# A change to a kernel

A Trainium2 kernel in raw Bass. Each change is traced through the code before it is run; then its result is given, and at the end why.

## The inputs

From the reference program:

~~~python
D_MODEL = 1024
BATCH = 1
SEQ = 128
DEPTH = 2
DEC_BATCH = 1
DEC_SEQ = 512
PAST_LEN = 128
GRID_W = 64
RMS_EPS = 1e-6
F32 = jnp.float32
DN_HEADS = 4
DN_DK = 128
DN_DV = 128
DN_W = DN_HEADS * DN_DK
DN_CONV = 5
DN_CHUNK = 64
DA_HEADS = 4
DA_DH = 64
DA_DV = 2 * DA_DH
DA_QK = DA_HEADS * 2 * DA_DH
DA_V = DA_HEADS * DA_DV
Q_BLOCK = 128
ROPE_BASE = 10000.0
HY_W = 512
HY_SHORT = 3
HY_BANDS = 8
HY_EMB = 1 + 2 * HY_BANDS
HY_ORDER = 64
HY_FAST_DECAY = 0.3
HY_SLOW_DECAY = 1.5
HY_TARGET = 1e-2
N_BRANCH = 3
D_FF = ((8 * D_MODEL // 3 + 255) // 256) * 256
COL_SIZES = (DN_W, DN_W, DN_W, 2 * DN_HEADS, 2 * DN_HEADS, DN_W,
             DA_QK, DA_QK, DA_V, 3 * HY_W, N_BRANCH * D_MODEL)
N_IN = sum(COL_SIZES)
kernel_name = 'hybrid_diffusion_deltanet_diffattn_hyena_step'
~~~

The reference program's inputs, by name, type and shape:

~~~text
x_prompt: float32 [1, 128, 1024]
x_sample: float32 [1, 512, 1024]
cache_k: float32 [1, 2, 4, 128, 128]
cache_v: float32 [1, 2, 4, 128, 128]
state_dn: float32 [1, 2, 2, 4, 128, 128]
c: float32 [1, 1024]
c_ctx: float32 [1024]
norm1_g: float32 [2, 1024]
norm2_g: float32 [2, 1024]
w_mod: float32 [2, 1024, 6144]
b_mod: float32 [2, 6144]
w_in: float32 [2, 1024, 8208]
dn_conv_w: float32 [2, 5, 1536]
dn_a_log: float32 [2, 2, 4]
dn_dt_bias: float32 [2, 2, 4]
dn_norm_g: float32 [2, 128]
da_lambda: float32 [2, 4, 64]
da_subln_g: float32 [2, 128]
hy_conv_w: float32 [2, 3, 1536]
hy_conv_b: float32 [2, 1536]
hy_w1: float32 [2, 17, 64]
hy_b1: float32 [2, 64]
hy_freq: float32 [2, 64]
hy_w2: float32 [2, 64, 64]
hy_b2: float32 [2, 64]
hy_w3: float32 [2, 64, 512]
hy_d: float32 [2, 512]
w_br_a: float32 [2, 512, 1024]
w_br_b: float32 [2, 512, 1024]
w_br_c: float32 [2, 512, 1024]
w_out: float32 [2, 1024, 1024]
w_ffn_in: float32 [2, 1024, 5632]
w_ffn_out: float32 [2, 2816, 1024]
final_g: float32 [1024]
~~~

## The kernel

This version passes the check below. Parts that the changes do not touch are left out, as marked.

~~~python
from contextlib import ExitStack
import math
import numpy as np
import concourse.bass as bass
from concourse import mybir
from concourse.alu_op_type import AluOpType as ALU
F32 = mybir.dt.float32
F32R = mybir.dt.float32r
ACT = mybir.ActivationFunctionType
AX_X = mybir.AxisListType.X
P = 128
D = 1024
KC = D // P
DEPTH = 2
NS, NP = 512, 128
NT = NS + NP
NCH = NT // P
H = 4
# ... lines 19 to 22 left out
PADW = 648
# ... lines 24 to 36 left out
FIRST_MOD = 16
PHASE_AT, UNITS, SPLITS = {}, 0, 0
# ... lines 39 to 43 left out
F_GROUPS = [(0, 8), (8, 8), (16, 6)]
def offsets(parts):
    at, out = 0, {}
# ... lines 47 to 62 left out
class Turns:
    def __init__(self, plan):
        total = {}
        self.where = {}
        for phase, times, fills in plan:
# ... lines 68 to 71 left out
            for name, bank in fills:
                b, base, k = self.where[phase, name]
# ... lines 74 to 77 left out
    def at(self, phase, name, layer, step=0):
        bank, base, k, per = self.where[phase, name]
        ahead = FIRST_FILLS if bank == "GP" else 0
        return bank, layer * self.total[bank] + step * per + (ahead + base + k + 1)
# ... lines 82 to 98 left out
    for step in range(4):
# ... lines 100 to 138 left out
        self.sem, self.per = sem, per
    def at(self, step, k):
        return step * self.per + k
def trunk_program(nc, W, PARAMS, CONSTS, ROPES, HYCS, FWD, INV, X, Y, KNEW, VNEW, SNEW):
    ctx = ExitStack()
    with ctx:
# ... lines 145 to 169 left out
        sc = sb("sc", 4352)
# ... lines 171 to 178 left out
        h_a = (tiles_of(room_b, 0, 8), tiles_of(room_b, 8, 4) + tiles_of(room_o, 4, 4))
        h_b = (tiles_of(room_a, 0, 8), tiles_of(room_a, 8, 8))
        h_c = (tiles_of(room_b, 0, 8), tiles_of(room_b, 8, 4) + tiles_of(room_o, 8, 4))
        o_m = (tiles_of(room_b, 0, 4), tiles_of(room_b, 4, 4))
        h_f = (tiles_of(room_o, 0, 8), tiles_of(room_o, 8, 4) + tiles_of(room_b, 0, 4))
        act_f = h_b
        xv = x[:, :].rearrange("p (k t) -> p k t", k=KC)
        hv = h[:, :].rearrange("p (k t) -> p k t", k=KC)
        PA = big[:, 0:16 * PADW].rearrange("p (i t) -> p i t", t=PADW)
# ... lines 188 to 192 left out
        def pr(name, rows=P):
            a, b = PAR[name]
            return par[0:rows, a:b]
# ... lines 196 to 198 left out
        def cut(tensor, at, *shape):
            n = int(np.prod(shape))
            v = tensor[:, at:at + n]
            if len(shape) == 2:
                v = v.rearrange("p (a b) -> p a b", a=shape[0])
            if len(shape) == 3:
                v = v.rearrange("p (a b c) -> p a b c", a=shape[0], b=shape[1])
            return v
# ... lines 207 to 216 left out
        mod_rows = sc[0:2, 1288:1800]
# ... lines 218 to 230 left out
        S = cut(big, PB0 + 7040, 2, P)
# ... lines 232 to 263 left out
        PBq = cut(big, PB0, 9, NT)
        VB = cut(big, PB0 + 8 * NT, NCH, 512)
        rope = sc[:, 0:N_ROPE]
        qall = cut(sc, 1024, NT)
        kall = cut(sc, 1664, 768)
        vall = cut(sc, 2432, 6, P)
        rtmp = cut(sc, 3200, NS)
# ... lines 271 to 277 left out
        hyc = cut(sc, 3072, N_HYC)
# ... lines 279 to 281 left out
        Ys = cut(sc, 0, 6, NS)
        Yp = cut(big, 4 * PADW + N_INV, 2, NS)
        tok = cut(big, 12 * PADW, NCH, 512)
        arg = cut(sc, 0, NT)
        redu = cut(sc, 640, NT)
        hdn = cut(sc, 1280, NT)
        dec = cut(sc, 1920, 512)
        ABSH = [cut(big, PB0 + N_FWD + c * 512, 512) for c in range(NCH)]
        ctmp = cut(sc, 0, CW)
        merged = hv
        sig = cut(big, PB0 + 5120, 4, NT)
        mtmp = cut(sc, 0, 2, NT)
        gsil = cut(big, PB0 + 4 * NT, 2, NT)
        rstd = cut(sc, 3200, NT)
        pair_g = ctx.enter_context(nc.psum_tensor("ps_G01", [P, 1024], F32))
        pair_h = ctx.enter_context(nc.psum_tensor("ps_GPM4", [P, 1024], F32))
        pair0 = ctx.enter_context(nc.psum_tensor("ps_M01", [P, 1024], F32))
        pair1 = ctx.enter_context(nc.psum_tensor("ps_M23", [P, 1024], F32))
# ... lines 300 to 303 left out
        def sem(name):
            return ctx.enter_context(nc.semaphore(name))
        def sig_(name, per):
            return Signal(sem(name), per)
# ... lines 308 to 310 left out
        unit_used = sem("unit_used")
        unit_split = sem("unit_split")
        h_split = sig_("h_split", 4)
        o_split = sem("o_split")
# ... lines 315 to 321 stand in the diff
        hf_hi = sig_("h_ffn_hi_ready", KC)
# ... lines 323 to 328 stand in the diff
        rows_delta = sig_("mod_rows_delta", 2)
# ... lines 330 to 336 left out
        y_stored = sem("y_stored")
# ... lines 338 to 344 stand in the diff
        hnorm = sig_("h_scaled", 2 * KC)
# ... lines 346 to 374 left out
        siluz = sig_("silu_z", 1)
# ... lines 376 to 382 stand in the diff
        neg_max = sig_("neg_max", 10)
# ... lines 384 to 390 stand in the diff
        c_tile = sem("proj_c_tiles")
# ... lines 392 to 401 left out
        gates = sem("gates_ready")
# ... lines 403 to 409 stand in the diff
        y_ready = sem("y_ready")
        block = ctx.enter_context(nc.Block())
        def turn(phase, name, layer, step=0):
            b, n = TURNS.at(phase, name, layer, step)
            return bank[b], filled[b], freed[b], n
        def unit_no(phase, k, layer, step):
            return layer * UNITS + step * len(PHASE_AT[phase][2]) + (FIRST_MOD + PHASE_AT[phase][0] + k)
        def unit_filled(phase, k, layer, step):
            return unit_used, unit_no(phase, k, layer, step) + 1
# ... lines 419 to 425 left out
        def staging(layer, n):
# ... lines 427 to 433 stand in the diff
                sp.dma_start(rv[:, s, :], W[s]).then_inc(landed[s], 16)
            with sp.Fori(1, (FIRST_MOD + DEPTH * UNITS) // RAW) as i:
                for s in range(RAW):
                    sp.wait_ge(unit_used, i * RAW + (s - RAW + 1))
                    sp.dma_start(rv[:, s, :], W[bass.ds(i * RAW + s, 1)].rearrange("a p n -> p (a n)")
                                 ).then_inc(landed[s], 16)
            sp.wait_ge(y_ready, 2)
            sp.dma_start(Y, hv).then_inc(y_stored, 16)
            sp.wait_ge(y_stored, 16)
            sp.wait_ge(state_stored.sem, 16 * DEPTH)
            sp.wait_ge(cache_stored.sem, 32 * DEPTH)
        @block.tensor
        def _(pe):
# ... lines 447 to 457 left out
            def by_parts(ap, w, n0, acts, a, b, chunks=KC, turned=None):
                for k in range(chunks):
                    for i, (wi, ai) in enumerate(((0, 0), (0, 1), (1, 0))):
                        m = pe.matmul(ap, w[wi][:, k, n0:n0 + P], acts[ai][k][:, a:b], start=(k == 0 and i == 0),
# ... lines 462 to 465 left out
            def tile_product(phase, name, t, layer, step, w, n0, acts, chunks=KC):
# ... lines 467 to 469 left out
                by_parts(tile[:, 0:HALF], w, n0, acts, 0, HALF, chunks, fl_a)
                return by_parts(tile[:, HALF:NT], w, n0, acts, HALF, NT, chunks, fl_b)
# ... lines 472 to 475 left out
            def products(phase, prefix, k, layer, step, acts, chunks=KC):
                for t in range(4):
                    w = parts(phase, k + t, layer, step)
                    tile_product(phase, f"{prefix}{t}", t, layer, step, w, 0, acts, chunks).then_inc(unit_used, 1)
            def modulation(k, slot, number):
# ... lines 481 to 484 left out
                m.then_inc(unit_used, 1)
            def mod_units(phase, ks, layer, step):
                per = len(PHASE_AT[phase][2])
                for k in ks:
                    if k % 4 == 0:
                        fill(phase, f"rows{k // 4}", layer, step)
                    n = FIRST_MOD + PHASE_AT[phase][0] + k
# ... lines 492 to 497 left out
            def sum_squares(phase, layer, src, k_count, wait):
                aps, fls = fill(phase, "ss_s", layer)
                app, flp = fill(phase, "ss_p", layer)
                for k in range(k_count):
                    pe.wait_ge(wait.sem, wait.at(layer, (0 if phase == "norm1" else KC) + k + 1))
                    ms = pe.matmul(aps, ones, src[:, k, 0:NS], start=(k == 0), stop=(k == k_count - 1))
                    if k == k_count - 1:
# ... lines 505 to 512 stand in the diff
                    modulation(s, s, 16 * i + 16)
# ... lines 514 to 520 stand in the diff
                ap, fl = fill("ba", "ba", L)
                for c in range(NCH):
                    for k in range(KC):
                        m = pe.matmul(ap[:, c * 16:(c + 1) * 16], hv[:, k, c * P:(c + 1) * P], w_ba[:, k, :],
# ... lines 525 to 528 left out
                with pe.Fori(0, 4) as i:
                    products("A", "t", 0, L, i, h_a)
# ... lines 531 to 548 left out
                with pe.Fori(0, H) as hd:
# ... lines 550 to 564 left out
                    for src, name in zip(kv, ("tok_k", "tok_v")):
                        ap, fl = f(name)
                        for c in range(4):
                            m = pe.transpose(ap[:, c * P:(c + 1) * P], src[:, c * P:(c + 1) * P], ident)
                        m.then_inc(fl, 1)
                    ap, fl = f("tok_p")
                    for i, src in enumerate(kv):
                        m = pe.transpose(ap[:, i * P:(i + 1) * P], src[:, NS + 2:NS + 2 + P], ident)
# ... lines 573 to 675 left out
                for s in range(2):
# ... lines 677 to 690 left out
                    m.then_inc(unit_used, 2)
# ... lines 692 to 698 left out
                with pe.Fori(0, H) as hd:
# ... lines 700 to 712 left out
                    for qb in range(4):
                        for m_ in range(2):
# ... lines 715 to 717 left out
                            pe.matmul(ap, q_, kall[rows, 0:NS], start=True, stop=True).then_inc(fl, 1)
                            ap, fl = f(f"S{m_}_{qb}b")
                            pe.matmul(ap[:, 0:P], q_, kall[rows, NS:NT], start=True, stop=True).then_inc(fl, 1)
# ... lines 721 to 738 left out
                    pe.transpose(ap[:, P:2 * P], kall[:, NT:NT + P], ident).then_inc(fl, 1)
# ... lines 740 to 744 left out
                    pe.matmul(ap[:, 0:P], vall[:, 5, :], aTp, start=True, stop=True).then_inc(fl, 1)
# ... lines 746 to 757 left out
                for (name_s, name_p), wname, rows, src, k in ((("h1_s", "h1_p"), "hy_w1", 17, z_, 0),
# ... lines 759 to 763 left out
                    pe.matmul(ap[0:64, :], pr(wname, rows), src[:, 0:NS], start=True, stop=True).then_inc(fl, 1)
                    ap, fl = fill("hyfil", name_p, L)
                    pe.sem_inc(passed, 1)
                    pe.matmul(ap[0:64, 0:NP], pr(wname, rows), src[:, NS:NT], start=True, stop=True).then_inc(fl, 1)
                pe.wait_ge(sin_done.sem, sin_done.at(L, 2))
                for c in range(NCH):
                    ap, fl = fill("hyfil", f"h3_{c}", L)
                    pe.matmul(ap, hdn[0:64, c * P:(c + 1) * P], pr("hy_w3", 64), start=True, stop=True).then_inc(fl, 1)
# ... lines 772 to 803 left out
                spectra("hydft", "X")
# ... lines 805 to 822 left out
                with pe.Fori(0, 3) as b:
                    for half in range(2):
                        products("mix", f"g{half}_", 6 * half, L, b, h_b)
                        if half == 0:
                            pe.wait_ge(o_split, L * 3 + b + 1)
                        for s in range(2):
                            w = parts("mix", 6 * half + 4 + s, L, b, 256)
                            for t in range(2):
                                m = tile_product("mix", f"b{half}_{2 * s + t}", t, L, b, w, t * P, o_m, 4)
                                if t == 0:
                                    m.then_inc(branch_even, 1)
                            m.then_inc(unit_used, 1)
                pe.wait_ge(m_split.sem, m_split.at(L, 1))
                pe.sem_inc(passed, 1)
                with pe.Fori(0, 2) as i:
                    products("out", "t", 0, L, i, h_b)
                sum_squares("norm2", L, hv, KC, sq_ready)
                pe.wait_ge(hf_split.sem, hf_split.at(L, 1))
                for g, (first, n) in enumerate(F_GROUPS):
                    pe.sem_inc(passed, 1)
                    with pe.Fori(0, n // 2) as i:
                        products(f"f1_{g}", "t", 0, L, i, h_f)
                    pe.wait_ge(act_ready, L * (FT // 2) + ((first + n) // 2))
# ... lines 846 to 852 stand in the diff
                ap, fl, fr, n = turn(phase, name, layer, step)
# ... lines 854 to 858 left out
            def read_tile(phase, name, t, layer, step, unit, dst_s, dst_p, func=ACT.Copy):
                _, fr_b = drained(phase, name + "_b", layer, step, unit)
                _, _, fr_a, _ = turn(phase, name + "_a", layer, step)
                nc.scalar.activation(dst_s, over_banks[t % 2][:, 0:NS], func).then_inc(fr_a, 1)
# ... lines 863 to 869 stand in the diff
            act.drain()
            nc.scalar.activation(cond[:, :], cn("cond"), ACT.Silu).then_inc(cond_ready, 1)
# ... lines 872 to 891 stand in the diff
            def shift(layer, k0, mod_at):
                for k in range(KC):
                    act.wait_ge(hnorm.sem, hnorm.at(layer, k0 + k + 1))
                    nc.scalar.activation(hv[:, k, 0:NS], hv[:, k, 0:NS], ACT.Identity,
                                         bias=modv[:, mod_at + k, 0:1])
# ... lines 897 to 909 stand in the diff
                nc.scalar.activation(beta, bav[:, :, 0:8], ACT.Sigmoid)
# ... lines 911 to 914 left out
                nc.scalar.activation(tmpd, tmpd, ACT.Exp, scale=-1.0)
                nc.scalar.activation(expa, pr("a_log"), ACT.Exp)
# ... lines 917 to 921 left out
                with act.Fori(0, 4) as i:
# ... lines 923 to 938 left out
                def norms(j, reader):
                    ap, fr = reader(("ssq_q", "ssq_k", "ssq_p")[j])
                    if j < 2:
                        nc.scalar.activation(sq[:, j, 0:NS], ap, ACT.Sqrt, bias=epsc[:, 1 - j:2 - j],
                                             scale=float(P) if j == 0 else 1.0).then_inc(fr, 1)
                    else:
                        nc.scalar.activation(sq[:, 0, NS:NT], ap[:, 0:P], ACT.Sqrt, bias=epsc[:, 1:2], scale=float(P))
# ... lines 946 to 951 left out
                with act.Fori(0, H) as hd:
# ... lines 953 to 981 left out
                    copy_rows(mod_rows, rows_delta.sem)
# ... lines 983 to 991 left out
                    for d in range(2):
                        ap, fr = f(["vn_pf", "vn_pb"][d])
                        nc.scalar.activation(vn[:, 2 + d, :], ap[:, 0:P], ACT.Copy,
                                             scale=beta[:, 4, bass.ds(hd + 4 * d, 1)]).then_inc(fr, 1)
# ... lines 996 to 998 left out
                    for step in range(4):
                        for d in range(2):
                            c = step if d == 0 else 3 - step
                            ap, fr = f(f"vn{step}_{'fb'[d]}")
                            nc.scalar.activation(vn[:, d, :], ap[:, 0:P], ACT.Copy,
                                                 scale=beta[:, c, bass.ds(hd + 4 * d, 1)]).then_inc(fr, 1)
# ... lines 1005 to 1007 left out
                        if step == 2:
                            drained("delta", "rows1", L, hd, 7)
                            copy_rows(mod_rows, rows_delta.sem)
# ... lines 1011 to 1014 left out
                    act.drain()
# ... lines 1016 to 1022 stand in the diff
                    for t in range(4):
                        read_tile("B", f"t{t}", t, L, i, t, tiles(PBq, i * 4 + t, 0, NS), tiles(PBq, i * 4 + t, NS, NT))
                for u in range(4):
                    n = FIRST_MOD + PHASE_AT["V"][0] + u
                    act.wait_ge(landed[n % RAW], 16 * (L * (UNITS // RAW) + (n // RAW + 1)))
                    if u < 2:
                        act.wait_ge(unit_used, L * UNITS + (n - u))
# ... lines 1030 to 1032 left out
                for s in range(2):
                    for c in range(3):
                        ap, fr = drained("V", f"c{c}_{s}", L, 0, 2 * s + 1 if c == 2 else None)
                        n = 2 if c < 2 else 1
                        nc.scalar.activation(VB[:, 2 * c:2 * c + n, 2 * s * P:2 * (s + 1) * P],
                                             ap[:, 0:n * 2 * P].rearrange("p (a b) -> p a b", a=n), ACT.Copy).then_inc(fr, 1)
                act.drain()
                act.dma_start(VNEW[bass.ds(L, 1)].rearrange("a p n -> p (a n)"), VB[:, 4, :]
# ... lines 1041 to 1044 left out
                with act.Fori(0, H) as hd:
# ... lines 1046 to 1055 left out
                    for qb in range(5):
                        for m_ in range(2):
                            act.wait_ge(neg_max.sem, neg_max.at(Q, 2 * qb + m_ + 1))
                            if qb < 4:
# ... lines 1060 to 1062 left out
                                nc.scalar.activation(pp[:, qb % 2, m_, :], pair[:, 0:NT], ACT.Exp,
                                                     bias=mx[:, qb % 2, m_:m_ + 1], scale=0.125,
                                                     accum_out=rsum[:, qb % 2, m_:m_ + 1]).then_inc(freed[ba], 1)
                                act.drain().then_inc(freed[bb], 1)
                            else:
                                ap, fr = f(f"S_p{m_}")
                                nc.scalar.activation(pp[:, 0, m_, 0:P], ap[:, 0:P], ACT.Exp,
                                                     bias=mx[:, 0, m_:m_ + 1], scale=0.125,
# ... lines 1071 to 1080 left out
                    copy_rows(mod_rows_b, rows_attn.sem)
# ... lines 1082 to 1085 left out
                    act.drain().then_inc(attn_room, 1)
# ... lines 1087 to 1089 left out
                    nc.scalar.activation(osq[:, 0:NS], ap, ACT.Sqrt, bias=epsc[:, 0:1], scale=1.0 / P).then_inc(fr, 1)
                    ap, fr = f("oss_p")
                    nc.scalar.activation(osq[:, NS:NT], ap[:, 0:P], ACT.Sqrt, bias=epsc[:, 0:1], scale=1.0 / P
                                         ).then_inc(fr, 1)
                    act.drain().then_inc(orms_b.sem, 1)
                act.drain()
# ... lines 1096 to 1102 stand in the diff
                act.wait_ge(pads_zero.sem, pads_zero.at(L, 2))
                act.sem_inc(passed, 1)
                with act.Fori(0, 3) as i:
# ... lines 1106 to 1115 left out
                for c in range(NCH):
                    if c:
                        act.wait_ge(filt_ready.sem, filt_ready.at(L, c))
                    nc.scalar.activation(dec, hyc[:, da:db], ACT.Exp, scale=hyc[:, na + c:na + c + 1])
# ... lines 1120 to 1136 left out
                    nc.scalar.activation(tok[:, 4, j * P:(j + 1) * P], ap[:, 0:P], ACT.Copy).then_inc(fr, 1)
                    act.drain().then_inc(gvtok.sem, 1)
# ... lines 1139 to 1145 stand in the diff
                    act.wait_ge(unit_used, unit_no("mix", 0, L, b))
                    for k in range(4):
                        nc.scalar.activation(o_m[0][k], ov[:, bass.ds(b * 4 + k, 1), :].rearrange("p a t -> p (a t)"),
                                             ACT.Copy).then_inc(om_hi, 1)
                    for half in range(2):
                        B = (L * 3 + b) * 2 + half
                        for t in range(4):
                            if t == 0:
                                act.wait_ge(merge, B * 2 + 2)
                                act.sem_inc(passed, 1)
                            read_tile("mix", f"g{half}_{t}", t, L, b, 6 * half + t, sig[:, t, 0:NS], sig[:, t, NS:NT],
# ... lines 1157 to 1169 stand in the diff
                        I = L * (FT // 2) + i + first // 2
                        act.wait_ge(act_room, I + 1)
# ... lines 1172 to 1175 left out
                        act.wait_ge(act_lin, I + 1)
# ... lines 1177 to 1185 stand in the diff
                ap, fl, fr, n = turn(phase, name, layer, step)
# ... lines 1187 to 1191 left out
            def low_tiles(src, acts, sem_, value, done):
                for k in range(len(src)):
                    dve.wait_ge(sem_, value + k)
                    tt(acts[1][k], src[k], acts[0][k].bitcast(F32), ALU.subtract)
                dve.drain().then_inc(done, 1)
            htiles = [hv[:, k, :] for k in range(KC)]
# ... lines 1198 to 1202 left out
            def tile_product(phase, name, t, layer, step, unit, combine):
# ... lines 1204 to 1206 left out
                    dve.wait_ge(*unit_filled(phase, unit, layer, step))
# ... lines 1208 to 1214 stand in the diff
            dve.memset(epsc[:, 0:1], EPS)
            dve.memset(epsc[:, 1:2], P * EPS)
            for b in BANKS:
                dve.sem_inc(freed[b], 1)
            dve.sem_inc(merge, 2)
            dve.sem_inc(act_room, 1)
# ... lines 1221 to 1227 stand in the diff
            dve.drain()
            with dve.Fori(0, DEPTH) as L:
# ... lines 1230 to 1233 left out
                def gains(i, at, g):
                    stt(gainv[:, i, :, :], modv[:, at:at + KC, :], 1.0,
# ... lines 1236 to 1248 stand in the diff
                for i in range(2):
                    tt(cut(sc, 3840 + 64 * i, 64), lv[:, 2 * i, :], lv[:, 2 * i + 1, :], ALU.mult)
                dve.drain()
                nc.vector.tensor_reduce(lamc[:, 0:2], cut(sc, 3840, 2, 64), AX_X, ALU.add)
                ts(subg, pr("sub_g"), pr("one_minus_lam"), None, ALU.mult)
# ... lines 1254 to 1258 left out
                tt(tmpc, bav[:, :, 8:16], pr("dt_bias").unsqueeze(1).to_broadcast([P, NCH, 8]), ALU.add)
# ... lines 1260 to 1279 left out
                cw = pr("conv").rearrange("p (i d) -> p i d", d=5)
                def convolve(j, d, n):
                    src = PA[:, bass.ds(n + 4 * j, 1), 0:PADW].rearrange("p a t -> p (a t)")
                    tap = cw[:, bass.ds(n + 4 * j, 1), d]
                    if d == 0:
                        ts(ahead[:, j, :], src[:, 0:CW], tap, None, ALU.mult)
                    else:
                        stt(ahead[:, j, :], src[:, d:d + CW], tap, ahead[:, j, :], ALU.mult, ALU.add)
# ... lines 1288 to 1296 left out
                nc.vector.reciprocal(sq, sq)
                dve.drain()
                with dve.Fori(0, H) as hd:
# ... lines 1300 to 1309 left out
                    def interaction(g, first, n):
                        dve.wait_ge(decay.sem, decay.at(Q, g + 1))
                        for c in range(n):
                            src = kk[:, c * P:(c + 1) * P] if g < 2 else kp[:, 0:P]
# ... lines 1314 to 1318 left out
                    def query_decay(g, first, n):
                        for c in range(n) if g == 2 else range(1):
                            a, b = (first + c, first + c + 1) if g == 2 else (first, first + n)
                            src = (kp[:, P:2 * P].rearrange("p (a b) -> p a b", a=1) if g == 2
# ... lines 1323 to 1355 left out
                    sv = pr("state").rearrange("p (i n) -> p i n", i=8)
# ... lines 1357 to 1360 left out
                    add_bias(L * groups + hd * 2 + (first_groups + 1), hd * 8 + 16, pr("b_mod")[:, bass.ds(hd * 8 + 16, 4)])
# ... lines 1362 to 1367 left out
                    for step in range(4):
# ... lines 1369 to 1387 left out
                            tt(oacc[:, c, :], t1[:, d, :], ap[:, 0:P], ALU.add).then_inc(fr, 1)
                        if step == 0:
# ... lines 1390 to 1397 stand in the diff
                    nc.vector.reciprocal(orn, orn)
# ... lines 1399 to 1406 left out
                    stt(ot[:, 0:NS], ap, pr("dn_g"), zt[:, 2:514], ALU.mult, ALU.mult).then_inc(fr, 1)
                    ap, fr = f("oT_p")
                    stt(ot[:, NS:NT], ap[:, 0:P], pr("dn_g"), zt[:, 516:644], ALU.mult, ALU.mult).then_inc(fr, 1)
                    dve.drain().then_inc(head_done.sem, 1)
                low_tiles(htiles, h_b, hi_ready.sem, hi_ready.at(L, KC + 1), h_split.sem)
                for u in range(4):
                    n = FIRST_MOD + PHASE_AT["V"][0] + u
# ... lines 1414 to 1420 left out
                tt(lamc[:, 5:6], lamc[:, 4:5], pr("lam_init"), ALU.subtract)
# ... lines 1422 to 1424 left out
                def rotate(reader, n):
                    for j, (name, dst) in enumerate((("rot_q", qall), ("rot_k", kall))):
                        src = PBq[:, bass.ds(n + 4 * j, 1), 0:NS].rearrange("p a t -> p (a t)")
                        tt(dst[:, 0:NS], src, rope[:, ca:cb], ALU.mult)
# ... lines 1429 to 1435 left out
                with dve.Fori(0, H) as hd:
# ... lines 1437 to 1439 left out
                    def maxima(qb):
                        for m_ in range(2):
                            if qb < 4:
                                for part in "ab":
                                    b, n = TURNS.at("attn", f"S{m_}_{qb}{part}", L, hd)
                                    dve.wait_ge(filled[b], n)
                                src = (pair0, pair1, pair_g)[(2 * qb + m_) % 3][:, 0:NT]
                            else:
                                b, n = TURNS.at("attn", f"S_p{m_}", L, hd)
                                dve.wait_ge(filled[b], n)
                                src = bank[b][:, 0:P]
# ... lines 1451 to 1481 left out
                low_tiles(htiles, h_c, hi_ready.sem, hi_ready.at(L, 2 * KC + 1), h_split.sem)
# ... lines 1483 to 1487 left out
                with dve.Fori(0, 3) as i:
                    for t in range(4):
                        dve.wait_ge(c_tile, L * 12 + i * 4 + (t + 1))
                        dve.sem_inc(passed, 1)
                        src = PA[:, bass.ds(i * 4 + t, 1), 0:PADW].rearrange("p a t -> p (a t)")
# ... lines 1493 to 1499 left out
                for j, (ns_, np_, b_) in enumerate((("h1_s", "h1_p", "hy_b1"), ("h2_s", "h2_p", "hy_b2"))):
                    ap, fr = drained("hyfil", ns_, L)
                    ts(arg[0:64, 0:NS], ap[0:64, :], pr(b_, 64), pr("hy_fr", 64), ALU.add, ALU.mult).then_inc(fr, 1)
                    ap, fr = drained("hyfil", np_, L)
                    ts(arg[0:64, NS:NT], ap[0:64, 0:NP], pr(b_, 64), pr("hy_fr", 64), ALU.add, ALU.mult).then_inc(fr, 1)
# ... lines 1505 to 1520 left out
                nc.vector.reciprocal(hyn, ap[:, 0:8].rearrange("p (a b) -> p a b", a=2)).then_inc(fr, 1)
# ... lines 1522 to 1529 left out
                for i in range(4):
                    rows = P if i < 3 else FQ_P
                    ic, is_ = (i, 3 + i) if i < 3 else (6, 7)
                    xc, frc = drained("hydft", f"X{ic}", L)
                    xs, frs = drained("hydft", f"X{is_}", L)
# ... lines 1535 to 1546 left out
                for j in range(4):
                    ts(ov[:, 8 + j, :], ov[:, 8 + j, :], pr("hy_d")[:, j:j + 1], None, ALU.mult)
# ... lines 1549 to 1564 left out
                low_tiles(htiles, h_b, hi_ready.sem, hi_ready.at(L, 3 * KC + 1), h_split.sem)
# ... lines 1566 to 1568 left out
                with dve.Fori(0, 3) as b:
# ... lines 1570 to 1574 left out
                    for half in range(2):
                        B = (L * 3 + b) * 2 + half
                        dve.wait_ge(gates, B + 1)
                        for s in range(2):
                            t0 = 4 * half + 2 * s
                            for t in range(2):
                                def gated(ap, a, z, q):
                                    return tt(mtmp[:, t, a:z], ap, sig[:, 2 * s + t, a:z], ALU.mult)
                                if t == 0:
                                    dve.wait_ge(branch_even, (L * 3 + b) * 4 + (2 * half + s + 1))
                                tile_product("mix", f"b{half}_{2 * s + t}", t, L, b, 6 * half + 4 + s if t else None, gated)
# ... lines 1586 to 1589 left out
                low_tiles(htiles, h_b, mg_hi.sem, mg_hi.at(L, 1), m_split.sem)
                def residual(phase, step, mod_at):
                    for t in range(4):
                        def add(ap, a, z, q):
                            xt = xv[:, bass.ds(step * 4 + t, 1), a:z].rearrange("p a t -> p (a t)")
                            gc = modv[:, bass.ds(step * 4 + (mod_at + t), 1), q]
                            return stt(xt, ap, gc, xt, ALU.mult, ALU.add)
# ... lines 1597 to 1604 stand in the diff
                    dve.sem_inc(passed, 1)
                    with dve.Fori(0, n // 2) as i:
# ... lines 1607 to 1616 left out
                        tt(lo, gsil, hi.bitcast(F32), ALU.subtract)
                        dve.drain().then_inc(act_ready, 1)
# ... lines 1619 to 1627 stand in the diff
                dve.drain().then_inc(y_ready, 1)
        @block.gpsimd
        def _(pool):
            def split(phase, units, layer, step=0):
                kinds = PHASE_AT[phase][2]
                for k in units:
                    q = kinds[:k].count("w")
                    base = FIRST_MOD + PHASE_AT[phase][0] + k
                    slot, to = base % RAW, (PHASE_AT[phase][1] + q) % HI
                    pool.wait_ge(landed[slot], 16 * (layer * (UNITS // RAW) + step * (len(kinds) // RAW) + (base // RAW + 1)))
                    pool.wait_ge(unit_used, layer * UNITS + step * len(kinds) + (base - 1))
# ... lines 1639 to 1645 left out
            def split_phase(phase, times, layer):
                kinds = PHASE_AT[phase][2]
                units = [k for k in range(len(kinds)) if kinds[k] == "w"]
                with pool.Fori(0, times) as i:
                    split(phase, units, layer, i)
            with pool.Fori(0, DEPTH) as L:
# ... lines 1652 to 1655 left out
                with pool.Fori(0, H) as hd:
# ... lines 1657 to 1659 left out
                    def head_columns(src):
                        return src.rearrange("p c (d h) -> p c d h", d=2)[:, :, :, bass.ds(hd, 1)].rearrange(
# ... lines 1662 to 1669 left out
                    for part, gu in ((ghh.bitcast(F32), gu_hi), (gh_lo, gu_lo)):
                        for g, first, n in G3:
                            for c in range(n):
                                d = g if g < 2 else c
                                ch = c if g < 2 else 4
                                nc.gpsimd.tensor_scalar(gu[:, (first + c) * P:(first + c + 1) * P], tri[:, d, :],
                                                        part[:, ch, d:d + 1], None, ALU.mult)
# ... lines 1677 to 1707 left out
                pool.wait_ge(proj_b.sem, proj_b.at(L, 1))
# ... lines 1709 to 1726 stand in the diff
                    split_phase(phase, times, L)
# ... lines 1728 to 1734 left out
def axial_rope():
    half = 32
    inv = (np.float32(10000.0) ** (-np.arange(0, half, 2, dtype=np.float32) / half)).astype(np.float32)
# ... lines 1738 to 1772 left out
    at = 0
# ... lines 1774 to 1815 left out
    at = FIRST_MOD
# ... lines 1817 to 1836 left out
        for part in order:
# ... lines 1838 to 1893 left out
~~~

## The check

Each version is built for the chip and then run in the instruction-level simulator with its race detector on. The run must end, and the outputs must be finite and agree with the reference within bounds. A version can fail by a data race, a semaphore race, a deadlock, NaN or inf, wrong values, a read of memory that it has not written, or a refusal by the build. The simulator fills memory that was never written with NaN and refuses most reads of bytes that still belong to an earlier tile.

## Change 1, to the kernel above

~~~diff
--- before.py
+++ after.py
@@ -315,7 +315,6 @@
         m_split = sig_("merged_split", 1)
         hf_split = sig_("h_ffn_split", 1)
         inverse_done = sem("inverse_done")
-        mod_ready = sig_("mod_ready", 1)
         hi_ready = sig_("hi_tiles_ready", 4 * KC)
         om_hi = sem("o_hi_ready")
         mg_hi = sig_("merged_hi_ready", KC)
@@ -323,6 +322,7 @@
         act_lin = sem("act_product_ready")
         act_hi = sem("act_hi_ready")
         consts_in = sem("consts_in")
+        x_in = sem("x_in")
         passed = sem("passed")
         cond_ready = sem("cond_ready")
         rows_first = sem("first_mod_rows")
@@ -338,7 +338,7 @@
         state_stored = sig_("state_stored", 16)
         cache_stored = sig_("cache_stored", 32)
         attn_room = sem("attn_rooms_free")
-        layer_done = sig_("layer_done", 1)
+        layer_done = sig_("layer_done", 2)
         pads_zero = sig_("pads_zero", 2)
         sq_ready = sig_("squares_ready", 2 * KC)
         rms_ready = sig_("rms_ready", 2)
@@ -376,7 +376,6 @@
         head_done = sig_("delta_head_done", 1)
         v_rounded = sig_("v_units_rounded", 4)
         proj_b = sig_("proj_b_ready", 1)
-        lam_done = sig_("lambda_ready", 2)
         lam_dot = sig_("lambda_dots", 1)
         qcopy = sig_("attn_copies", 1)
         rot_done = sig_("rotated", 2)
@@ -384,7 +383,6 @@
         exp_done = sig_("exp_done", 10)
         a_ready = sig_("a_ready", 5)
         at_copied = sig_("aT_copied", 9)
-        o_copied = sig_("o_copied", 2)
         osq_done = sig_("o_squared", 1)
         orms_b = sig_("o_rms_b", 1)
         attn_done = sig_("attn_head_done", 1)
@@ -403,7 +401,7 @@
         branch_even = sem("even_branch_tile_ready")
         merge = sem("merge_done")
         merged_ready = sig_("merged_ready", 1)
-        xres1 = sig_("x_after_mix", 1)
+        xres1 = sig_("x_after_mix", 2)
         gate_silu = sem("gate_silu")
         act_ready = sem("act_ready")
         act_room = sem("act_room_free")
@@ -427,7 +425,6 @@
             return layer * (H + 1) + n
         @block.sync
         def _(sp):
-            sp.dma_start(xv, X).then_inc(consts_in, 16)
             sp.dma_start(con[:, :], CONSTS).then_inc(consts_in, 16)
             rv = ring[:, :].rearrange("p (s n) -> p s n", s=RAW)
             for s in range(RAW):
@@ -505,8 +502,8 @@
                         ms.then_inc(fls, 1)
                     mp = pe.matmul(app[:, 0:NP], ones, src[:, k, NS:NT], start=(k == 0), stop=(k == k_count - 1))
                 mp.then_inc(flp, 1)
-            pe.wait_ge(consts_in, 32)
             pe.wait_ge(cond_ready, 1)
+            sum_squares("norm1", 0, hv, KC, sq_ready)
             with pe.Fori(0, FIRST_MOD // 4) as i:
                 pe.wait_ge(freed["GP"], i * 2 + 1)
                 for s in range(4):
@@ -514,7 +511,6 @@
                 pe.wait_ge(rows_first, i + 1)
                 turn_rows(mod_rows)
             with pe.Fori(0, DEPTH) as L:
-                sum_squares("norm1", L, hv, KC, sq_ready)
                 pe.wait_ge(h_ready.sem, h_ready.at(L, 1))
                 pe.wait_ge(par_in.sem, par_in.at(L, 16))
                 w_ba = pr("w_ba").rearrange("p (k n) -> p k n", k=KC)
@@ -846,7 +842,7 @@
                     pe.sem_inc(passed, 1)
                     with pe.Fori(0, 2) as i:
                         products(f"f2_{g}", "t", 0, L, i, act_f, n)
-            sum_squares("norm1", DEPTH, hv, KC, sq_ready)
+                sum_squares("norm1", L + 1, hv, KC, sq_ready)
         @block.scalar
         def _(act):
             def drained(phase, name, layer, step=0, unit=None):
@@ -863,7 +859,8 @@
                 nc.scalar.activation(dst_p, over_banks[t % 2][:, NS:NT], func).then_inc(fr_b, 1)
             def tiles(view, at, a, b):
                 return view[:, bass.ds(at, 1), a:b].rearrange("p a t -> p (a t)")
-            act.wait_ge(consts_in, 32)
+            act.dma_start(xv, X).then_inc(x_in, 16)
+            act.wait_ge(consts_in, 16)
             nc.scalar.activation(ident_r[:, :], cn("ident"), ACT.Copy)
             nc.scalar.activation(ones_r[:, :], cn("ones"), ACT.Copy)
             nc.scalar.activation(big_r[:, :], cn("big"), ACT.Copy)
@@ -872,20 +869,17 @@
             def copy_rows(rows, ready):
                 nc.scalar.activation(rows, bank["GP"][0:2, :], ACT.Copy).then_inc(freed["GP"], 1)
                 act.drain().then_inc(ready, 1)
-            with act.Fori(0, FIRST_MOD // 4) as i:
-                act.wait_ge(unit_used, i * 4 + 4)
-                copy_rows(mod_rows, rows_first)
-            def squares(layer, base):
-                for k in range(KC):
+            def squares(tiles_):
+                for k in tiles_:
                     nc.scalar.activation(hv[:, k, :], xv[:, k, :], ACT.Square).then_inc(sq_ready.sem, 1)
-            def rms_root(phase, layer, k):
+            def rms_root(phase, layer):
                 ap, fr = drained(phase, "ss_s", layer)
                 nc.scalar.activation(rstd[:, 0:NS], ap, ACT.Sqrt, bias=epsc[:, 0:1], scale=1.0 / D).then_inc(fr, 1)
                 ap, fr = drained(phase, "ss_p", layer)
                 nc.scalar.activation(rstd[:, NS:NT], ap[:, 0:NP], ACT.Sqrt, bias=epsc[:, 0:1], scale=1.0 / D
                                      ).then_inc(fr, 1)
                 act.drain().then_inc(rms_ready.sem, 1)
-            def round_tiles(layer, src, acts, sem_, value0=None):
+            def round_tiles(src, acts, sem_):
                 for k in range(len(src)):
                     nc.scalar.activation(acts[0][k], src[k], ACT.Copy).then_inc(sem_, 1)
             htiles = [hv[:, k, :] for k in range(KC)]
@@ -897,13 +891,17 @@
                     nc.scalar.activation(hv[:, k, NS:NT], hv[:, k, NS:NT], ACT.Identity,
                                          bias=modv[:, mod_at + k, 1:2])
                 act.drain()
+            act.wait_ge(x_in, 16)
+            squares(range(KC))
+            rms_root("norm1", 0)
+            with act.Fori(0, FIRST_MOD // 4) as i:
+                act.wait_ge(unit_used, i * 4 + 4)
+                copy_rows(mod_rows, rows_first)
             with act.Fori(0, DEPTH) as L:
                 act.dma_start(par[:, :], PARAMS[bass.ds(L, 1)].rearrange("a p n -> p (a n)")).then_inc(par_in.sem, 16)
-                squares(L, 0)
-                rms_root("norm1", L, 1)
                 shift(L, 0, 0)
                 act.drain().then_inc(h_ready.sem, 1)
-                round_tiles(L, htiles, h_a, hi_ready.sem)
+                round_tiles(htiles, h_a, hi_ready.sem)
                 ap, fl, fr, n = turn("ba", "ba", L)
                 act.wait_ge(fl, n)
                 bav = ap[:, 0:80].rearrange("p (c n) -> p c n", c=NCH)
@@ -1016,7 +1014,7 @@
                     nc.scalar.activation(orn, orn, ACT.Sqrt, bias=epsc[:, 0:1], scale=1.0 / P)
                     act.drain().then_inc(orms.sem, 1)
                 act.wait_ge(head_done.sem, head_done.at(L, 0) * H + H)
-                round_tiles(L, htiles, h_b, hi_ready.sem)
+                round_tiles(htiles, h_b, hi_ready.sem)
                 act.wait_ge(state_stored.sem, state_stored.at(L, 16))
                 act.sem_inc(passed, 1)
                 with act.Fori(0, 2) as i:
@@ -1096,7 +1094,7 @@
                 act.dma_start(KNEW[bass.ds(L, 1)].rearrange("a p n -> p (a n)"), big[:, 6528:6528 + H * P]
                               ).then_inc(cache_stored.sem, 16)
                 act.wait_ge(rot_done.sem, rot_done.at(rotation(L, H), 2))
-                round_tiles(L, htiles, h_c, hi_ready.sem)
+                round_tiles(htiles, h_c, hi_ready.sem)
                 act.wait_ge(attn_done.sem, attn_done.at(L, 0) * H + H)
                 act.wait_ge(cache_stored.sem, cache_stored.at(L, 32))
                 act.dma_start(hyc, HYCS).then_inc(hyc_in.sem, 16)
@@ -1139,7 +1137,7 @@
                 act.wait_ge(gv_ready.sem, gv_ready.at(L, 4))
                 act.dma_start(inv, INV).then_inc(inv_in.sem, 16)
                 act.wait_ge(hy_done.sem, hy_done.at(L, 1))
-                round_tiles(L, htiles, h_b, hi_ready.sem)
+                round_tiles(htiles, h_b, hi_ready.sem)
                 act.sem_inc(passed, 1)
                 with act.Fori(0, 3) as b:
                     act.wait_ge(merge, (L * 3 + b) * 4 + 2)
@@ -1157,13 +1155,14 @@
                                       ACT.Sigmoid)
                         act.drain().then_inc(gates, 1)
                 act.wait_ge(merged_ready.sem, merged_ready.at(L, 1))
-                round_tiles(L, htiles, h_b, mg_hi.sem)
-                act.wait_ge(xres1.sem, xres1.at(L, 1))
-                squares(L, KC)
-                rms_root("norm2", L, 2)
+                round_tiles(htiles, h_b, mg_hi.sem)
+                for half in range(2):
+                    act.wait_ge(xres1.sem, xres1.at(L, half + 1))
+                    squares(range(4 * half, 4 * half + 4))
+                rms_root("norm2", L)
                 shift(L, KC, 24)
                 act.drain().then_inc(h_ready.sem, 1)
-                round_tiles(L, htiles, h_f, hf_hi.sem)
+                round_tiles(htiles, h_f, hf_hi.sem)
                 for g, (first, n) in enumerate(F_GROUPS):
                     act.sem_inc(passed, 1)
                     with act.Fori(0, n // 2) as i:
@@ -1177,9 +1176,10 @@
                         nc.scalar.activation(room_a[:, bass.ds(i * 2 * NT, 2 * NT)].rearrange("p (a t) -> p a t", a=2),
                                              gsil, ACT.Copy)
                         act.drain().then_inc(act_hi, 1)
-                act.wait_ge(layer_done.sem, layer_done.at(L, 1))
-            squares(DEPTH, 0)
-            rms_root("norm1", DEPTH, 1)
+                for half in range(2):
+                    act.wait_ge(layer_done.sem, layer_done.at(L, half + 1))
+                    squares(range(4 * half, 4 * half + 4))
+                rms_root("norm1", L + 1)
         @block.vector
         def _(dve):
             def drained(phase, name, layer, step=0, unit=None):
@@ -1208,7 +1208,7 @@
                 combine(over_banks[t % 2][:, 0:NS], 0, NS, 0).then_inc(fr_a, 1)
                 combine(over_banks[t % 2][:, NS:NT], NS, NT, 1).then_inc(fr_b, 1)
             tt, ts, stt = nc.vector.tensor_tensor, nc.vector.tensor_scalar, nc.vector.scalar_tensor_tensor
-            def inverse_rms(k, value):
+            def inverse_rms(value):
                 dve.wait_ge(rms_ready.sem, value)
                 nc.vector.reciprocal(rstd, rstd)
                 dve.drain()
@@ -1221,7 +1221,8 @@
             dve.sem_inc(attn_room, 1)
             dve.sem_inc(inverse_done, 1)
             dve.drain()
-            dve.wait_ge(consts_in, 32)
+            dve.wait_ge(consts_in, 16)
+            inverse_rms(rms_ready.at(0, 1))
             first_groups, groups = FIRST_MOD // 4, 3 * H
             with dve.Fori(0, first_groups) as i:
                 add_bias(i + 1, i * 4, cn("b_first")[:, bass.ds(i * 4, 4)])
@@ -1236,13 +1237,12 @@
                         pr(g).unsqueeze(2).to_broadcast([P, KC, 2]), ALU.add, ALU.mult)
                     dve.drain()
                 gains(0, 8, "g1")
-                def scale(i, layer, value):
-                    inverse_rms(i, value)
+                def scale(i):
                     for k in range(KC):
                         for q, (a, b) in enumerate(((0, NS), (NS, NT))):
                             stt(hv[:, k, a:b], xv[:, k, a:b], gainv[:, i, k, q:q + 1], rstd[:, a:b], ALU.mult, ALU.mult)
                         dve.drain().then_inc(hnorm.sem, 1)
-                scale(0, L, rms_ready.at(L, 1))
+                scale(0)
                 dve.wait_ge(h_ready.sem, h_ready.at(L, 1))
                 low_tiles(htiles, h_a, hi_ready.sem, hi_ready.at(L, 1), h_split.sem)
                 lv = pr("lam").rearrange("p (i n) -> p i n", i=4)
@@ -1390,8 +1390,9 @@
                             dve.wait_ge(rq_ready.sem, rq_ready.at(staging(L, hd + 1), 1))
                         if step == 3:
                             dve.drain().then_inc(osum.sem, 1)
-                        quarter = cut(sc, 1926 + step * (NT // 2), NT // 2)
-                        nc.vector.reciprocal(quarter, quarter)
+                        for part in ((0,), (1,), (), (2, 3))[step]:
+                            quarter = cut(sc, 1926 + part * (NT // 2), NT // 2)
+                            nc.vector.reciprocal(quarter, quarter)
                         dve.drain()
                     add_bias(L * groups + hd * 2 + (first_groups + 2), hd * 8 + 20, pr("b_mod")[:, bass.ds(hd * 8 + 20, 4)])
                     dve.wait_ge(orms.sem, orms.at(Q, 1))
@@ -1597,8 +1598,9 @@
                         tile_product(phase, f"t{t}", t, L, step, t, add)
                 with dve.Fori(0, 2) as i:
                     residual("out", i, 16)
-                dve.drain().then_inc(xres1.sem, 1)
-                scale(1, L, rms_ready.at(L, 2))
+                    dve.drain().then_inc(xres1.sem, 1)
+                inverse_rms(rms_ready.at(L, 2))
+                scale(1)
                 dve.wait_ge(h_ready.sem, h_ready.at(L, 2))
                 low_tiles(htiles, h_f, hf_hi.sem, hf_hi.at(L, 1), hf_split.sem)
                 for g, (first, n) in enumerate(F_GROUPS):
@@ -1619,9 +1621,10 @@
                         dve.sem_inc(act_room, 1)
                     with dve.Fori(0, 2) as i:
                         residual(f"f2_{g}", i, 40)
+                        if g == len(F_GROUPS) - 1:
+                            dve.drain().then_inc(layer_done.sem, 1)
                     dve.drain()
-                dve.drain().then_inc(layer_done.sem, 1)
-            inverse_rms(0, rms_ready.at(DEPTH, 1))
+                inverse_rms(rms_ready.at(L + 1, 1))
             for q, (a, b) in enumerate(((0, NS), (NS, NT))):
                 for k in range(KC):
                     stt(hv[:, k, a:b], xv[:, k, a:b], cn("final_g")[:, k:k + 1], rstd[:, a:b], ALU.mult, ALU.mult)
@@ -1709,18 +1712,17 @@
                 pool.sem_inc(passed, 1)
                 with pool.Fori(0, H) as hd:
                     Q = L * H + hd
-                    with ExitStack():
-                        src_q = PBq[:, bass.ds(hd, 1), NS:NT].rearrange("p a t -> p (a t)")
-                        src_k = PBq[:, bass.ds(hd + 4, 1), NS:NT].rearrange("p a t -> p (a t)")
-                        kc = pr("k_ctx").rearrange("p (i n) -> p i n", i=H)[:, bass.ds(hd, 1), :].rearrange("p a t -> p (a t)")
-                        vc = pr("v_ctx").rearrange("p (i n) -> p i n", i=H)[:, bass.ds(hd, 1), :].rearrange("p a t -> p (a t)")
-                        pool.wait_ge(attn_room, Q + 1)
-                        nc.gpsimd.tensor_copy(qall[:, NS:NT], src_q)
-                        nc.gpsimd.tensor_copy(kall[:, NT:NT + P], src_k)
-                        nc.gpsimd.tensor_copy(kall[:, NS:NT], kc)
-                        nc.gpsimd.tensor_copy(vall[:, 0:4, :], VB[:, 0:4, bass.ds(hd * P, P)])
-                        nc.gpsimd.tensor_copy(vall[:, 5, :], VB[:, 4, bass.ds(hd * P, P)])
-                        nc.gpsimd.tensor_copy(vall[:, 4, :], vc)
+                    src_q = PBq[:, bass.ds(hd, 1), NS:NT].rearrange("p a t -> p (a t)")
+                    src_k = PBq[:, bass.ds(hd + 4, 1), NS:NT].rearrange("p a t -> p (a t)")
+                    kc = pr("k_ctx").rearrange("p (i n) -> p i n", i=H)[:, bass.ds(hd, 1), :].rearrange("p a t -> p (a t)")
+                    vc = pr("v_ctx").rearrange("p (i n) -> p i n", i=H)[:, bass.ds(hd, 1), :].rearrange("p a t -> p (a t)")
+                    pool.wait_ge(attn_room, Q + 1)
+                    nc.gpsimd.tensor_copy(qall[:, NS:NT], src_q)
+                    nc.gpsimd.tensor_copy(kall[:, NT:NT + P], src_k)
+                    nc.gpsimd.tensor_copy(kall[:, NS:NT], kc)
+                    nc.gpsimd.tensor_copy(vall[:, 0:4, :], VB[:, 0:4, bass.ds(hd * P, P)])
+                    nc.gpsimd.tensor_copy(vall[:, 5, :], VB[:, 4, bass.ds(hd * P, P)])
+                    nc.gpsimd.tensor_copy(vall[:, 4, :], vc)
                     pool.drain().then_inc(qcopy.sem, 1)
                 for phase, times in (("C", 3), ("mix", 3), ("out", 2), ("f1_0", 4), ("f2_0", 2), ("f1_1", 4), ("f2_1", 2),
                                      ("f1_2", 3), ("f2_2", 2)):
~~~

### Trace

1. The diff, hunk by hunk.
 - Semaphores: `mod_ready`, `lam_done`, `o_copied` go. `x_in` is new. `layer_done` and `xres1` go to 2 per layer.
 - SP: the load of `xv` goes, leaving one load on `consts_in`.
 - PE: `consts_in` wait removed; `sum_squares("norm1", 0, ...)` now precedes the first modulation loop, and the per-layer call moves to the end of the layer with `L + 1`.
 - ACT: loads `xv` on its own queue and waits `consts_in` 16. `squares`, `rms_root("norm1", 0)` now come before the `copy_rows` loop. The norm2 and next norm1 squares are split in halves. Helper arguments change.
 - DVE: `consts_in` 16, then `inverse_rms(rms_ready.at(0, 1))` before the first `add_bias`. `scale` loses its `inverse_rms`. Reciprocals of quarters 2 and 3 both move to step 3. `xres1` and `layer_done` are incremented per residual trip.
 - Pool: only the empty `ExitStack` is removed.

2. Constants and x. SP now gives `consts_in` 16 once, and the ACT and DVE waits ask 16. PE's wait is replaced by `cond_ready` 1. ACT raises that after its 16-wait, after writing `ones_r` and `ident_r`, and after `act.drain()`. So the constants that ACT and PE use are ordered. `xv` lands under `x_in`, full count 16, and ACT waits 16 before its first `Square`. DVE's first read of `xv`, in `scale(0)`, follows `rms_ready` 1, which follows those squares. Closed. Any user of `consts_in` in the omitted lines cannot be checked.

3. Could the startup form a cycle? PE needs `cond_ready` (ACT) and `sq_ready` 1..8 (ACT, after x). ACT's root needs PE's ss fills. DVE needs `rms_ready` 1. `add_bias` comes later and, before the layer loop, is needed only by the modulation turns after i=0. The ss fills wait `freed[...]` first turns, which DVE gives by `dve.sem_inc(freed[b], 1)` before any wait of its own. No cycle shows; the bank of `ss_s` is assigned in omitted lines.

4. Semaphore numbers. `sq_ready` has 16 per layer: norm1 of layer 0 is 1..8, norm2 is 9..16, and norm1 of layer 1 waits (0+1)*16+1..8 = 17..24. Layer 1's norm2 is 25..32, and the final norm1 is 33..40. `rms_ready`: 1, 2, 3, 4, 5; DVE waits `at(0,1)`=1, `at(0,2)`=2, `at(1,1)`=3, `at(1,2)`=4, `at(2,1)`=5. `xres1`: waits 1, 2 in layer 0 and 3, 4 in layer 1, with two drains a layer. `layer_done` is raised only when `g == 2`, two trips: 1, 2 then 3, 4. All agree.

5. Does the half split overwrite something? In norm2, ACT writes `hv` tiles 0..3 after `out` trip 0. The earlier readers of `hv` (= `merged`) are ACT's own `round_tiles` and DVE's `low_tiles`, drained before `residual`. PE's `out` reads `h_b`. At the layer end, `hv` was last read by `low_tiles(htiles, h_f, ...)`, before the FFN residuals. ACT reads `xv` 0..3 while DVE trip 1 writes `xv` 4..7, since `step * 4 + t` is disjoint. Closed by the `dve.drain().then_inc` inside each loop.

6. Does `rstd` (sc 3200 to 3840) survive from its early computation to `scale(0)`? `mod_rows` is sc 1288 to 1800, and the lambda scratch starts at 3840 and comes after `scale(0)`. The next norm1's root is written after `layer_done`, and DVE's last read in `scale(1)` precedes that. Loading `par` at the next layer follows ACT's `layer_done` waits. Closed on the printed lines.

7. Quarters: sc 1926 + 4*320 = 3206. Step 0 does part 0, step 1 part 1, step 2 none, step 3 parts 2 and 3, so each is inverted once. A `dve.drain()` follows before later uses. Closed.

8. Who orders `epsc` for the new early root? ACT now runs `nc.scalar.activation(rstd[:, 0:NS], ap, ACT.Sqrt, bias=epsc[:, 0:1], ...)` as its first cross-engine consumer. DVE writes it by `dve.memset(epsc[:, 0:1], EPS)`. The consecutive DVE lines are: two memsets, then `dve.sem_inc(freed[b], 1)` for the banks, then `merge`, `act_room`, `attn_room`, `inverse_done`, and only then `dve.drain()`. No increment is attached to the memset, and no drain stands between it and the `freed` increments.

9. The chain to ACT's read is: `freed[b]` ≥ 1, PE's fill, the ss matmuls, `filled`, ACT's `drained("norm1", "ss_s", 0)`. Its first link is a standalone increment. On its PSUM page the Trainium skill states that a semaphore increment on a sequencer instruction fires when earlier engine instructions are dispatched, not complete, and that an increment attached to a drain is the completion signal. So this chain does not carry the memset's completion.

10. Is there another link from DVE's drain to ACT before this read? `cond_ready` comes from ACT itself; `x_in` and `consts_in` come from DMA. `sq_ready` is ACT's. `rms_ready` is raised by ACT after the read. DVE's first action past its drain is `wait_ge(consts_in, 16)`, then waiting for `rms_ready`: it signals nothing between the drain and ACT's root. So no printed path carries it.

11. In the order before the change, ACT first ran four trips of `copy_rows`. PE's trip i=1 waited `freed["GP"]` ≥ 3. That count needs, beyond the start value and ACT's copy, the release that goes with DVE's `add_bias`, which comes after DVE's drain; the helper's body is omitted. That chain ordered the memset before ACT's trip 1 and so before `rms_root`. Moving the root ahead of the loop takes away this transitive order.

12. By time, the memset is long done when x has landed and the matmuls have run, so values would be right. The remaining doubt is whether the detector treats a standalone `sem_inc` as ordered behind earlier writes of the same engine. The kernel elsewhere writes `drain().then_inc` where data is handed over, which fits the stricter reading.

13. Weighing: counts, halves, rstd lifetime and the x load all close. The one open access is ACT's read of `epsc` in `rms_root("norm1", 0)`, against a DVE memset covered only by increments placed before the drain. It is met at startup on every schedule, ahead of any other risk. The forecast is a data race on `epsc`; should the detector count the standalone increment as ordering, the version would pass.

Verdict before the run: it fails with a data race (chance of passing: 37 in 100).

### Result

The version failed with a data race.

~~~text
RaceCondition: Single-core race (core 0)
READ(small_61) without proper synchronization with prior op WRITE(small_61) which is DVE instruction #1, but this READ is only synchronized with DVE instructions through #0.
Prior Instruction I-7044 : DVE Memset out=[dt.float32@small_61_set:[[96, 128], [1, 1]]] mode=Const constant=897988541 
Current Instruction I-5425 : ACT Activation wait:S[filled_M2]>=1 out=[dt.float32@sc_62_set+3200:[[4352, 128], [1, 512]]] in=[dt.float32@ps_M23_set:[[1024, 128], [1, 512]], dt.float32@small_61_set:[[96, 128], [1, 1]], 0.0009765625, 0] func=ActivationFunctionType.Sqrt  update:S[freed_M2]++1
~~~

## Trying a fix

Steps 8 to 11 found this fault. `small_61` holds `epsc`; DVE instruction #1 is the 1e-6 memset (constant 897988541), I-5425 is the Sqrt with scale 1/1024. Its chain through `filled_M2` starts at the standalone increment of `freed_M2`, which carries DVE only through #0.

~~~diff
--- before.py
+++ after.py
@@ -1216,5 +1216,5 @@
             dve.memset(epsc[:, 1:2], P * EPS)
             for b in BANKS:
-                dve.sem_inc(freed[b], 1)
+                dve.drain().then_inc(freed[b], 1)
             dve.sem_inc(merge, 2)
             dve.sem_inc(act_room, 1)
~~~

Each bank's start release now completes only after both memsets, so PE's fill, `filled` and ACT's roots inherit that order for `ss_s` and `ss_p` alike. Every bank still receives exactly one increment, and the drains wait on no other engine, so counts and startup order stay. The remaining risk is a second fault hidden behind this early one, in the moved norm1 calls or the halves; steps 3 to 7 found none in the printed lines. Chance of passing: 84 in 100.

The patched version passed the check.

The run confirms that releases attached to drains close the reported race and that no second fault lay behind it; the patched version was not run on a chip. The patch cures the fault. It orders more than ACT's read needs: every bank's start release now follows the memsets, so no bank's first fill can overlap them. The moved calls and the halves were tested only together, so no single hunk is proven.

## Why change 1 failed

The deciding rule is on the Trainium skill's PSUM page: an increment on a sequencer instruction fires once earlier work is dispatched, not complete, while one on a drain marks completion.

Before the change, `rms_root` followed four `copy_rows` trips. PE's trip 1 waited for `freed["GP"]` at 3, likely needing the release in `add_bias`, after DVE's startup drain (its body is left out).

On a chip the same edge is missing, but x's DMA and eight squares precede the read, so whether a stale value would ever be read is not run and unclear.

The trace in hindsight. The forecast was right, and steps 8 to 10 decided it. Step 2 is false in "PE's wait is replaced by `cond_ready` 1": that wait already stood as an unchanged line, and only the `consts_in` wait went. Step 1 is false in "Reciprocals of quarters 2 and 3 both move to step 3": quarter 3 was already inverted at step 3, and only quarter 2 moves there. The counts of steps 4 and 7 recount correctly: `rms_ready` 1 to 5, and 1926 + 4*320 = 3206. Step 11 rests on the left-out body of `add_bias`. Step 12's "values would be right" is a guess on timing, not run. Its doubt about the detector is settled: a standalone `sem_inc` does not cover the memset. Step 3's absence of a startup cycle, and the closings of steps 4 to 7, fit the patched version, which keeps those lines and passed.

To carry over. When an engine's first read of a constant moves ahead of a startup loop, check which increment proves that the writer finished: a bare `sem_inc` before the drain does not, and the edge may have come only through the loop that it now precedes.
